# A change to a kernel

A Trainium2 kernel in Tile. Each change is traced through the code before it is run; then its result is given, and at the end why.

## The inputs

From the reference program:

~~~python
D_MODEL = 1024
BATCH = 1
SEQ = 1024
DEPTH = 2
MIX_WIDTH = D_MODEL
POOL_WIDTH = D_MODEL // 4
SG_WIDTH = D_MODEL // 4
SB_WIDTH = D_MODEL // 2
POOL_WINDOWS = (2, 4, 8, 16)
N_POOL_GROUPS = len(POOL_WINDOWS)
POOL_GW = POOL_WIDTH // N_POOL_GROUPS
CHUNK = 128
SG_HEADS = 4
SG_HD = SG_WIDTH // SG_HEADS
SB_HD = 64
SB_HEADS = SB_WIDTH // SB_HD
Q_BLOCK = 128
IN_COLS = POOL_WIDTH + 2 * SG_WIDTH + 3 * SB_WIDTH
D_FF = 4 * D_MODEL
EPS = 1e-6
kernel_name = "hybrid_pool_sgmlp_stickbreak_block"
_drawn_inputs = setup_inputs
def setup_inputs(seed: int = 0) -> dict:
    key = jax.random.key(seed)
    ks = jax.random.split(key, 16)
    f32 = jnp.float32
    nrm = lambda k, shape, s: jax.random.normal(k, shape, f32) * s
    return {
        "x": jax.random.normal(ks[0], (BATCH, SEQ, D_MODEL), f32),
        "norm1": 1.0 + nrm(ks[1], (DEPTH, D_MODEL), 0.02),
        "w_in": nrm(ks[2], (DEPTH, D_MODEL, IN_COLS), D_MODEL ** -0.5),
        "pool_w": nrm(ks[3], (DEPTH, N_POOL_GROUPS, POOL_GW, POOL_GW), POOL_GW ** -0.5),
        "pool_scale": 1.0 + nrm(ks[4], (DEPTH, POOL_WIDTH), 0.02),
        "sg_norm": 1.0 + nrm(ks[5], (DEPTH, SG_WIDTH), 0.02),
        "sg_w": nrm(ks[6], (DEPTH, SG_HEADS, CHUNK, CHUNK), 0.5 * CHUNK ** -0.5),
        "sg_b": 1.0 + nrm(ks[7], (DEPTH, SG_HEADS, CHUNK), 0.1),
        "w_out": nrm(ks[8], (DEPTH, MIX_WIDTH, D_MODEL), MIX_WIDTH ** -0.5),
        "norm2": 1.0 + nrm(ks[9], (DEPTH, D_MODEL), 0.02),
        "w_up": nrm(ks[10], (DEPTH, D_MODEL, D_FF), D_MODEL ** -0.5),
        "w_down": nrm(ks[11], (DEPTH, D_FF, D_MODEL), 0.5 * D_FF ** -0.5),
        "final_norm": 1.0 + nrm(ks[12], (D_MODEL,), 0.02),
    }
def setup_inputs(seed=0):
    import zlib
    import numpy as np
    out = dict(_drawn_inputs(seed))
    spreads = {}
    factors = {'norm1': 3.154, 'pool_scale': 6.15, 'sg_norm': 8.0, 'norm2': 4.087, 'final_norm': 2.892}
    for name, (base, spread) in spreads.items():
        noise = np.random.default_rng([zlib.crc32(name.encode()), seed]).standard_normal(out[name].shape)
        drawn = base * np.exp(spread * noise) if base else spread * noise
        out[name] = __import__('jax').numpy.asarray(drawn.astype(out[name].dtype))
    for name, factor in factors.items():
        out[name] = (out[name] * factor).astype(out[name].dtype)
    return out
~~~

## The kernel

This version passes the check below.

~~~python
from contextlib import ExitStack
import concourse.bass as bass
import concourse.tile as tile
from concourse import mybir
from concourse.masks import make_identity
F32 = mybir.dt.float32
F32R = mybir.dt.float32r
AF = mybir.ActivationFunctionType
ALU = mybir.AluOpType
PSUM = bass.MemoryType.PSUM
NOSYNC = mybir.DependencyClass.NoSync
P = 128
S = 1024
D = 1024
KT = D // P
CH = 512
NB = S // P
DEPTH = 2
NFT = 32
GRP = 4
NS = 4
NA = 8
NBIG = 4
BLK = (15, 11, 7, 3)
POOL_STEPS = 8
POOL_FROM = 22
PACED = 24
W_EARLY = 400
EVAC_EARLY = 400
TAIL = ((1, 0, 512), (0, 0, 256), (0, 256, 256))
OUT_POOL = (2, 5, 6)
EPS = 1e-6
WINDOWS = ((2, 4), (8, 16))
PADW = 16
GELU_A = 0.044715
GELU_B = 1.5957691216057308
ISQ = 0.125
C_N1 = 0
C_N2 = C_N1 + DEPTH * KT
C_NF = C_N2 + DEPTH * KT
C_PS = C_NF + KT
C_IC = C_PS + DEPTH * 2
C_END = C_IC + 2 * PADW
def trunk_kernel(tc, xT, w_in, w_out, w_up, w_down, pool_w, sgw, sgb, sgn, cst, outT):
    nc = tc.nc
    with ExitStack() as ctx:
        per = ctx.enter_context(tc.tile_pool(name="per", bufs=1))
        pps = ctx.enter_context(tc.tile_pool(name="pps", bufs=1, space=PSUM))
        ident = per.tile([P, P], F32, name="ident")
        make_identity(nc, ident)
        ones = per.tile([P, 2], F32, name="ones")
        nc.vector.memset(ones, 1.0)
        mhalf = per.tile([P, 4], F32, name="mhalf")
        nc.vector.memset(mhalf, -0.5)
        warm = per.tile([P, 2], F32, name="warm")
        nc.scalar.activation(warm, ones, AF.Sigmoid)
        cs = per.tile([P, C_END], F32, name="cs")
        nc.sync.dma_start(cs, cst)
        uid = [0]
        def nm(s):
            uid[0] += 1
            return f"{s}_{uid[0]}"
        def t512(tag, bufs, dt=F32, pool=None):
            return (pool or per).tile([P, CH], dt, tag=tag, name=nm(tag), bufs=bufs)
        def tmp():
            return t512("tmp", 4)
        def psj():
            return pps.tile([P, CH], F32, tag="pj", name=nm("pj"), bufs=2)
        misc = [None]
        def psm():
            return misc[0]()
        xh, xl, rbc, rst = {}, {}, {}, {}
        acc = {}
        def early(n):
            return tc.high_priority(offset=n)
        def split(hi, lo, src):
            nc.scalar.copy(hi, src)
            nc.vector.tensor_sub(lo, src, hi.bitcast(F32))
        def put_x(k, c, src, gain):
            g = cs[:, gain + k : gain + k + 1]
            h = t512("xh", 16, F32R)
            nc.scalar.activation(h, src, AF.Copy, scale=g)
            lo = t512("xl", 16, F32R)
            nc.vector.scalar_tensor_tensor(
                out=lo, in0=src, scalar=g, in1=h.bitcast(F32), op0=ALU.mult, op1=ALU.subtract
            )
            xh[k, c], xl[k, c] = h, lo
        def add_sq(k, c, src, two=None):
            if k == 0:
                acc[c] = []
            new = len(acc[c]) <= int(two is not None)
            if new:
                acc[c].append(t512("th", 2, F32, two) if acc[c] else t512("rbc", 3))
            a = acc[c][k % len(acc[c])]
            sq = a if new else tmp()
            if two is None or k % 2:
                nc.scalar.activation(sq, src, AF.Square)
            else:
                nc.gpsimd.tensor_mul(sq, src, src)
            if not new:
                (nc.vector if two is not None and k % 2 else nc.gpsimd).tensor_add(a, a, sq)
        def rms_col(c):
            rst[c] = inv_rms([[a[:, b * P : (b + 1) * P] for a in acc[c]] for b in range(4)])
        def inv_rms(blocks):
            ps = psm()
            n = len(blocks)
            for b, parts in enumerate(blocks):
                for i, a in enumerate(parts):
                    nc.tensor.matmul(ps[:, 2 * b : 2 * b + 2], a, ones, start=i == 0, stop=i == len(parts) - 1)
            r = per.tile([P, 4], F32, tag="rst", name=nm("rst"), bufs=4)
            nc.vector.tensor_scalar(
                out=r[:, 0:n], in0=ps[:, 0 : 2 * n].rearrange("p (b two) -> p b two", two=2)[:, :, 0],
                scalar1=1.0 / D, scalar2=EPS, op0=ALU.mult, op1=ALU.add,
            )
            nc.gpsimd.tensor_tensor(out=r[:, 0:n], in0=r[:, 0:n], in1=mhalf[:, 0:n], op=ALU.pow)
            return r
        def rms_row(c):
            rbc[c] = bcast(rst[c], 4)
        def bcast(r, n):
            pb = psm()
            for b in range(n):
                nc.tensor.matmul(pb[:, b * P : (b + 1) * P], r[:, b : b + 1].broadcast_to([P, P]), ident, start=True, stop=True)
            bc = t512("rbc", 3)
            nc.scalar.copy(bc[:, 0 : n * P], pb[:, 0 : n * P])
            return bc
        def rms(*cs_):
            for c in cs_:
                rms_col(c)
            for c in cs_:
                rms_row(c)
        def load_w(src, pool=None, tag="w", bufs=2):
            raw = per.tile([P, D], F32, tag="raw", name=nm("raw"), bufs=2)
            pool = pool or per
            h = pool.tile([P, D], F32R, tag=tag + "h", name=nm(tag + "h"), bufs=bufs)
            lo = pool.tile([P, D], F32R, tag=tag + "l", name=nm(tag + "l"), bufs=bufs)
            nc.sync.dma_start(raw, src)
            with early(W_EARLY):
                split(h, lo, raw)
            return h, lo
        pace = []
        def mm3(ps, wx, first, last):
            n = len(wx)
            for i, ((ah, al), (bh, bl)) in enumerate(wx):
                mm = nc.tensor.matmul(ps, ah, bh, start=first and i == 0, stop=False)
                if pace and first and i == 0:
                    tc.add_manual_dep(
                        mm.ins, pace.pop(), mybir.DependencyInfo(NOSYNC, mybir.DependencyReason.DATA), reason="pace"
                    )
                nc.tensor.matmul(ps, ah, bl, start=False, stop=False)
                nc.tensor.matmul(ps, al, bh, start=False, stop=last and i == n - 1)
        def proj(w, c, bank=None):
            ps = (bank or psj)()
            mm3(
                ps,
                [((w[0][:, k * P : (k + 1) * P], w[1][:, k * P : (k + 1) * P]), (xh[k, c], xl[k, c])) for k in range(KT)],
                True, True,
            )
            return ps
        def proj_tok(w2, c, o, out):
            for k in range(KT):
                xs_ = tuple(t[k, c][:, o * P : (o + 1) * P] for t in (xh, xl))
                ws_ = tuple(t[:, (k % 4) * 256 : (k % 4 + 1) * 256] for t in w2[k // 4])
                mm3(out, [(xs_, ws_)], k == 0, k == KT - 1)
        def tok_steps(w2, start, evac):
            bank = []
            def step(c, o):
                if o == 0:
                    start(c)
                if o % 2 == 0:
                    bank.append(psj())
                out = bank[-1][:, (o % 2) * 256 : (o % 2) * 256 + 256]
                proj_tok(w2, c, o, out)
                with early(EVAC_EARLY):
                    evac(c, o, out)
                if (c, o) == (0, 3):
                    prefetch()
            return [lambda c=c, o=o: step(c, o) for c in (1, 0) for o in range(4)]
        xd = ctx.enter_context(tc.tile_pool(name="xd", bufs=1, space=bass.MemoryType.DRAM))
        xres = {}
        for k in range(KT):
            for c in (1, 0):
                xres[0, k, c] = xT[k * P : (k + 1) * P, c * CH : (c + 1) * CH]
                xres[1, k, c] = xd.tile([P, CH], F32, tag=f"xd{k}{c}", name=f"xd_{k}_{c}")
        order = []
        for l in range(DEPTH):
            order += [w_in[l, i] for i in (4, 0, 12, 13, 5, 1, 6, 2, 14, 15, 7, 3, 8, 9, 16, 17, 10, 11)]
            order += [w_out[l, i] for i in (4, 5, 6, 7, 0, 1, 2, 3)]
            order += [w_up[l, i] for i in range(NFT)]
        ready = []
        def prefetch():
            if order:
                ready.append(load_w(order.pop(0)))
        def next_w(ahead=True):
            if not ready:
                prefetch()
            w = ready.pop(0)
            if ahead:
                prefetch()
            return w
        def next_two():
            return [next_w(False), next_w(False)]
        for l in range(DEPTH):
            yp = tc.tile_pool(name=f"yp{l}", bufs=1, side="right", reuse_waits="tile")
            yp_ = yp.__enter__()
            yatt, pa, xg, xu = {}, [], {}, {}
            arp = tc.tile_pool(name=f"ar{l}", bufs=1, side="right", reuse_waits="tile")
            ar = arp.__enter__()
            with (
                tc.tile_pool(name=f"at{l}", bufs=1, reuse_waits="tile") as at,
                tc.tile_pool(name=f"ap{l}", bufs=1, space=PSUM, reuse_waits="tile") as ap,
            ):
                misc[0] = lambda: ap.tile([P, CH], F32, tag="t", name=nm("t"), bufs=2)
                v2, kx, qh, ql = {}, {}, {}, {}
                HI = (slice(0, 64), slice(64, 128))
                LO = (slice(64, 128), slice(0, 64))
                def v_steps(hf):
                    w2 = []
                    def start(c):
                        if not w2:
                            w2.extend(next_two())
                        for pr in (2 * hf, 2 * hf + 1):
                            v2[pr, c] = (at if pr == 3 else ar).tile(
                                [P, 4, 2, P], F32R, tag=("v0", "v1", "v0", "v3")[pr], name=nm("v"), bufs=2
                            )
                    def evac(c, o, ps):
                        for i in range(2):
                            t = v2[2 * hf + i, c]
                            p3 = ps[:, i * P : (i + 1) * P].rearrange("p (h d) -> p h d", h=2)
                            sc = rst[c][:, o : o + 1]
                            nc.scalar.activation(t[:, o, :, 0:64], p3, AF.Copy, scale=sc)
                            nc.vector.scalar_tensor_tensor(
                                out=t[:, o, :, 64:128], in0=p3, scalar=sc,
                                in1=t[:, o, :, 0:64].bitcast(F32), op0=ALU.mult, op1=ALU.subtract,
                            )
                    return tok_steps(w2, start, evac)
                def k_evac(pr, c, ps):
                    t = tmp()
                    nc.vector.tensor_mul(t, ps, rbc[c])
                    for h in range(2):
                        kt = t512(f"kx{pr % 2}", 4, F32R, at if pr % 2 else ar)
                        nc.scalar.copy(kt[HI[h]], t[HI[h]])
                        nc.vector.tensor_sub(kt[LO[h]], t[HI[h]], kt[HI[h]].bitcast(F32))
                        kx[pr, h, c] = kt
                def q_evac(pr, c, ps):
                    t = tmp()
                    nc.vector.tensor_mul(t, ps, rbc[c])
                    qlo = t512("ql", 2, F32R, at)
                    for h in range(2):
                        qt = t512("qh", 4, F32R, at)
                        nc.scalar.copy(qt[HI[h]], t[HI[h]])
                        nc.gpsimd.tensor_scalar(
                            out=qt[LO[h]], in0=t[HI[h]], scalar1=1.0, scalar2=0.0, op0=ALU.mult, op1=ALU.add
                        )
                        nc.vector.tensor_sub(qlo[HI[h]], t[HI[h]], qt[HI[h]].bitcast(F32))
                        qh[pr, h, c] = qt
                    ql[pr, c] = qlo
                def qk_steps(pr):
                    w = []
                    def step(c, evac, new):
                        if new:
                            w.append(next_w())
                        ps = proj(w[-1], c)
                        with early(EVAC_EARLY):
                            evac(pr, c, ps)
                    return [
                        lambda c=c, evac=evac: step(c, evac, c == 1) for evac in (k_evac, q_evac) for c in (1, 0)
                    ]
                def sticks(pr, h, i):
                    c, o = divmod(i, 4)
                    qs = slice(o * P, (o + 1) * P)
                    prev, res = None, {}
                    for kc in ((0, 1) if c == 0 else (1,)):
                        lo = o * P if kc == c else 0
                        w = CH - lo
                        z = ap.tile([P, CH], F32, tag="z", name=nm("z"), bufs=3)
                        kt = kx[pr, h, kc]
                        nc.tensor.matmul(z[:, 0:w], qh[pr, h, c][:, qs], kt[:, lo:CH], start=True, stop=False)
                        mm = nc.tensor.matmul(z[:, 0:w], ql[pr, c][HI[h], qs], kt[HI[h], lo:CH], start=False, stop=True)
                        last_qk[0] = mm.ins.name
                        s = t512("s", NS, F32, at)
                        a = t512("a", NA, F32, at)
                        nc.scalar.activation(s[:, lo:CH], z[:, 0:w], AF.Sigmoid, scale=-ISQ)
                        nc.scalar.activation(a[:, lo:CH], z[:, 0:w], AF.Sigmoid, scale=ISQ)
                        if prev is None:
                            for t, fill in ((s, 1.0), (a, 0.0)):
                                nc.gpsimd.affine_select(
                                    out=t[:, lo : lo + P], in_=t[:, lo : lo + P], pattern=[[1, P]],
                                    compare_op=ALU.is_gt, fill=fill, base=0, channel_multiplier=-1,
                                )
                        else:
                            nc.gpsimd.tensor_mul(a[:, 0:1], a[:, 0:1], prev[:, CH - 1 : CH])
                        sl = s[:, lo:CH]
                        nc.vector.tensor_tensor_scan(
                            sl, sl, sl, 1.0 if prev is None else prev[:, CH - 1 : CH], ALU.mult, ALU.bypass
                        )
                        nc.gpsimd.tensor_mul(a[:, lo + 1 : CH], a[:, lo + 1 : CH], s[:, lo : CH - 1])
                        prev = s
                        res[kc] = a
                    return res
                def attend(pr, c, j, h, aw):
                    po = ap.tile([P, CH], F32, tag="av", name=nm("av"), bufs=1)
                    kbs = [2 * j + 1, 2 * j] + list(range(2 * j + 2, NB))
                    for u in range(0, len(kbs), 2):
                        pt = ap.tile([P, CH], F32, tag="t", name=nm("t"), bufs=2)
                        wd, spans = 0, []
                        for kb in kbs[u : u + 2]:
                            b0 = wd
                            for qq in range(2):
                                if kb < 2 * j + qq:
                                    continue
                                kc, ko = divmod(kb, 4)
                                nc.tensor.transpose(pt[:, wd : wd + P], aw[qq][kc][:, ko * P : (ko + 1) * P], ident)
                                wd += P
                            spans.append((kb, b0, wd))
                        th = t512("th", 2, F32R, at)
                        nc.scalar.copy(th[:, 0:wd], pt[:, 0:wd])
                        tl = t512("tl", 2, F32R, at)
                        nc.vector.tensor_sub(tl[:, 0:wd], pt[:, 0:wd], th[:, 0:wd].bitcast(F32))
                        for kb, b0, b1 in spans:
                            vv = v2[pr, kb // 4][:, kb % 4, h, :]
                            out = po[:, 0 : b1 - b0]
                            nc.tensor.matmul(out, vv, th[:, b0:b1], start=kb == kbs[0], stop=False)
                            nc.tensor.matmul(out, vv, tl[:, b0:b1], start=False, stop=kb == kbs[-1])
                    if (pr, c) not in yatt:
                        yatt[pr, c] = t512("y", 8, F32, yp_)
                    ysl = slice((j % 2) * 256, (j % 2) * 256 + 256)
                    yt = at.tile([P, 256], F32, tag="yt", name=nm("yt"), bufs=2)
                    nc.scalar.copy(yt[HI[h]], po[LO[h], 0:256])
                    nc.vector.tensor_add(yatt[pr, c][HI[h], ysl], po[HI[h], 0:256], yt[HI[h]])
                last_qk = [None]
                xs = {}
                def load_x(c, ks):
                    for k in ks:
                        xs[k, c] = t512(*(("a", NA) if len(xs) % 12 < 8 else ("s", NS)), F32, at)
                        nc.sync.dma_start(xs[k, c], xres[0, k, c])
                def use_x(c):
                    for k in range(KT):
                        put_x(k, c, xs[k, c], C_N1)
                    for k in range(KT):
                        add_sq(k, c, xs[k, c], at)
                if l == 0:
                    load_x(1, range(1))
                    prefetch()
                    load_x(1, range(1, 4))
                    prefetch()
                    load_x(1, range(4, 8))
                    use_x(1)
                    load_x(0, range(8))
                wkq = next_two()
                pkq = [ap.tile([P, CH], F32, tag="z", name=nm("z"), bufs=3) for _ in range(2)]
                for k in range(KT):
                    for w, ps in zip(wkq, pkq):
                        mm3(ps, [(tuple(t[:, k * P : (k + 1) * P] for t in w), (xh[k, 1], xl[k, 1]))], k == 0, k == KT - 1)
                if l == 0:
                    rms(1)
                    use_x(0)
                    rms(0)
                else:
                    rms(1, 0)
                k_evac(0, 1, pkq[0])
                q_evac(0, 1, pkq[1])
                units = [(pr, c, j, h) for pr in range(4) for c, j in ((1, 3), (1, 2), (0, 1), (0, 0)) for h in range(2)]
                fill = {}
                def spread(steps, lo, hi):
                    cost = [BLK[units[n][2]] for n in range(lo, hi)]
                    done, tot = 0, 0
                    for n in range(lo, hi):
                        tot += cost[n - lo]
                        upto = -(-len(steps) * tot // sum(cost))
                        fill.setdefault(n, []).extend(steps[done:upto])
                        done = upto
                vs = v_steps(0)
                def p0_step(i):
                    ps = proj(wkq[i], 0)
                    with early(EVAC_EARLY):
                        (k_evac, q_evac)[i](0, 0, ps)
                    prefetch()
                p0 = [lambda: p0_step(0), lambda: p0_step(1)]
                def pool_steps():
                    w = []
                    def step(i, c):
                        if c == 1:
                            w.append(next_w())
                            pa.append(ar.tile([P, S], F32, tag="v1", name=nm("pa"), bufs=2))
                        ps = proj(w[-1], c)
                        with early(EVAC_EARLY):
                            nc.vector.tensor_mul(pa[i][:, c * CH : (c + 1) * CH], ps, rbc[c])
                    return [lambda i=i, c=c: step(i, c) for i in range(2) for c in (1, 0)]
                def gate_v_steps():
                    w2 = []
                    def start(c):
                        if not w2:
                            w2.extend(next_two())
                        for hf in range(2):
                            xg[c, hf] = t512("kx0", 4, F32, ar)
                    def evac(c, o, ps):
                        nc.scalar.activation(
                            xg[c, o // 2][:, (o % 2) * 256 : (o % 2) * 256 + 256], ps, AF.Copy,
                            scale=rst[c][:, o : o + 1],
                        )
                    return tok_steps(w2, start, evac)
                def gate_u_steps():
                    w, t = [], []
                    def step(pr, c):
                        if c == 1:
                            w.append(next_w())
                            t.append(ar.tile([P, S], F32, tag="v0", name=nm("xu"), bufs=2))
                        xu[pr, c] = t[pr][:, c * CH : (c + 1) * CH]
                        ps = proj(w[-1], c)
                        with early(EVAC_EARLY):
                            nc.vector.tensor_mul(xu[pr, c], ps, rbc[c])
                    return [lambda pr=pr, c=c: step(pr, c) for pr in range(2) for c in (1, 0)]
                fill[0] = p0 + vs[0:4]
                fill[2] = vs[4:6]
                fill[3] = vs[6:8]
                spread(qk_steps(1), 4, 8)
                spread(qk_steps(2), 8, 16)
                vs = v_steps(1)
                fill[15] += vs[0:2]
                fill[16] = vs[2:4]
                spread(vs[4:8], 17, 20)
                spread(qk_steps(3), 19, 24)
                rest = pool_steps() + gate_v_steps() + gate_u_steps()
                spread(rest[0:POOL_STEPS], POOL_FROM, 32)
                pend = None
                for n, (pr, c, j, h) in enumerate(units):
                    aw = [sticks(pr, h, 2 * j + e) for e in range(2)]
                    if pend is not None:
                        attend(*pend)
                    for f in fill.get(n, ()):
                        if n >= PACED:
                            pace[:] = [last_qk[0]]
                        f()
                        pace.clear()
                    pend = (pr, c, j, h, aw)
                attend(*pend)
                for f in rest[POOL_STEPS:]:
                    f()
            pop = tc.tile_pool(name=f"po{l}", bufs=1, space=PSUM, reuse_waits="tile")
            pop_ = pop.__enter__()
            def pso():
                return pop_.tile([P, CH], F32, tag="po", name=nm("po"), bufs=4)
            def psg():
                return pop_.tile([P, CH], F32, tag="pg", name=nm("pg"), bufs=2)
            misc[0] = psg
            yq = tc.tile_pool(name=f"yq{l}", bufs=1, side="right", reuse_waits="tile")
            yq_ = yq.__enter__()
            yh, yl = {}, {}
            def split_y(half):
                for k in range(4):
                    for c in (1, 0):
                        if half == 1:
                            src = yatt[k, c]
                        elif k < 2:
                            src = pa[k][:, c * CH : (c + 1) * CH]
                        else:
                            src = xu[k - 2, c]
                        h, lo = t512("yh", 8, F32R, yq_), t512("yl", 8, F32R, yq_)
                        split(h, lo, src)
                        yh[4 * half + k, c], yl[4 * half + k, c] = h, lo
            def out_proj(half, evac):
                for mp in range(4):
                    w = next_w()
                    for me in range(2):
                        m = 2 * mp + me
                        for c in (1, 0):
                            ps = pso()
                            mm3(
                                ps,
                                [
                                    (
                                        tuple(t[:, (me * 4 + k) * P : (me * 4 + k + 1) * P] for t in w),
                                        (yh[4 * half + k, c], yl[4 * half + k, c]),
                                    )
                                    for k in range(4)
                                ],
                                True, True,
                            )
                            evac(m, c, ps)
            x1 = {}
            def first(m, c, ps):
                xr = tmp()
                nc.sync.dma_start(xr, xres[l, m, c])
                x1[m, c] = t512("xh", 16)
                nc.vector.tensor_add(x1[m, c], ps, xr)
            with tc.tile_pool(name=f"mx{l}", bufs=1, reuse_waits="tile") as mx:
                def big(dt=F32):
                    return mx.tile([P, S], dt, tag="big", name=nm("big"), bufs=NBIG)
                pw = tmp()[:, 0:256].rearrange("p (i d) -> p i d", i=2)
                nc.gpsimd.memset(pw, 0.0)
                for g in range(4):
                    r = slice((g % 2) * 64, (g % 2) * 64 + 64)
                    nc.sync.dma_start(pw[r, g // 2, r], pool_w[l, g])
                pwh = mx.tile([P, 2, P], F32R, name="pwh")
                nc.scalar.copy(pwh, pw)
                pwl = mx.tile([P, 2, P], F32R, name="pwl")
                nc.vector.tensor_sub(pwl, pw, pwh.bitcast(F32))
                for i in range(2):
                    a = pa[i]
                    cur, wdw = a, 1
                    sums = {}
                    while wdw < WINDOWS[i][1]:
                        rows = slice(64, 128) if 2 * wdw == WINDOWS[i][1] else slice(0, 128)
                        nx = big()
                        ln = S - wdw
                        nc.gpsimd.tensor_add(nx[rows, 0:ln], cur[rows, 0:ln], cur[rows, wdw:S])
                        nc.vector.tensor_copy(nx[rows, ln:S], cur[rows, ln:S])
                        cur = nx
                        wdw *= 2
                        sums[wdw] = cur
                    E0 = S - PADW
                    for e in range(2):
                        rows = slice(64 * e, 64 * e + 64)
                        win = WINDOWS[i][e]
                        sm = sums[win]
                        ic = cs[rows, C_IC + i * PADW : C_IC + (i + 1) * PADW]
                        nc.vector.tensor_mul(sm[rows, E0:S], sm[rows, E0:S], ic)
                        nc.vector.tensor_sub(a[rows, E0:S], sm[rows, E0:S], a[rows, E0:S])
                        nc.vector.scalar_tensor_tensor(
                            out=a[rows, 0:E0], in0=sm[rows, 0:E0], scalar=1.0 / win, in1=a[rows, 0:E0],
                            op0=ALU.mult, op1=ALU.subtract,
                        )
                    dh = big(F32R)
                    nc.scalar.copy(dh, a)
                    dl = big(F32R)
                    nc.vector.tensor_sub(dl, a, dh.bitcast(F32))
                    psc = cs[:, C_PS + 2 * l + i : C_PS + 2 * l + i + 1]
                    for c in (1, 0):
                        csl = slice(c * CH, (c + 1) * CH)
                        ps = psg()
                        mm3(ps, [((pwh[:, i, :], pwl[:, i, :]), (dh[:, csl], dl[:, csl]))], True, True)
                        nc.scalar.activation(a[:, csl], ps, AF.Copy, scale=psc)
                sw = tmp().rearrange("p (h t) -> p h t", h=4)
                nc.sync.dma_start(sw, sgw[l])
                nc.gpsimd.affine_select(
                    out=sw, in_=sw, pattern=[[0, 4], [-1, P]], compare_op=ALU.is_ge, fill=0.0,
                    base=0, channel_multiplier=1,
                )
                swh = mx.tile([P, 4, P], F32R, name="swh")
                nc.scalar.copy(swh, sw)
                swl = mx.tile([P, 4, P], F32R, name="swl")
                nc.vector.tensor_sub(swl, sw, swh.bitcast(F32))
                sb = mx.tile([P, 2, P], F32, name="sb")
                nc.sync.dma_start(sb, sgb[l])
                gn = mx.tile([P, 256], F32, name="gn")
                nc.sync.dma_start(gn, sgn[l].partition_broadcast(P))
                def gelu(dst, src, t):
                    nc.gpsimd.tensor_mul(t, src, src)
                    nc.gpsimd.tensor_scalar(out=t, in0=t, scalar1=GELU_A, scalar2=1.0, op0=ALU.mult, op1=ALU.add)
                    nc.gpsimd.tensor_mul(t, t, src)
                    nc.scalar.activation(t, t, AF.Sigmoid, scale=GELU_B)
                    nc.vector.tensor_mul(dst, src, t)
                for c in (1, 0):
                    t = big()
                    ss = mx.tile([P, 4], F32, tag="ss", name=nm("ss"), bufs=2)
                    for hf in range(2):
                        x = xg[c, hf]
                        th = t[:, hf * CH : (hf + 1) * CH]
                        gelu(x, x, th)
                        for o in range(2):
                            sl = slice(o * 256, (o + 1) * 256)
                            nc.scalar.activation(
                                th[:, sl], x[:, sl], AF.Square, accum_out=ss[:, 2 * hf + o : 2 * hf + o + 1]
                            )
                    nc.vector.tensor_scalar(out=ss, in0=ss, scalar1=1.0 / 256, scalar2=EPS, op0=ALU.mult, op1=ALU.add)
                    nc.gpsimd.tensor_tensor(out=ss, in0=ss, in1=mhalf, op=ALU.pow)
                    vh, vl = big(F32R), big(F32R)
                    for hf in range(2):
                        x = xg[c, hf]
                        for o in range(2):
                            sl = slice(o * 256, (o + 1) * 256)
                            nc.vector.scalar_tensor_tensor(
                                out=x[:, sl], in0=x[:, sl], scalar=ss[:, 2 * hf + o : 2 * hf + o + 1], in1=gn,
                                op0=ALU.mult, op1=ALU.mult,
                            )
                        split(vh[:, hf * CH : (hf + 1) * CH], vl[:, hf * CH : (hf + 1) * CH], x)
                    for pr in range(2):
                        u = xu[pr, c]
                        gelu(u, u, t512("gt", 3, F32, mx))
                        g = t512("gt", 3, F32, mx)
                        for b2 in range(2):
                            ps = psg()
                            for e in range(2):
                                o = 2 * b2 + e
                                vs = slice(o * 256 + pr * P, o * 256 + pr * P + P)
                                rhs = tuple(
                                    w_[:, 2 * pr : 2 * pr + 2, :].rearrange("p h t -> p (h t)") for w_ in (swh, swl)
                                )
                                mm3(ps[:, 256 * e : 256 * e + 256], [((vh[:, vs], vl[:, vs]), rhs)], True, True)
                            p4 = ps.rearrange("p (b h t) -> p b h t", b=2, h=2)
                            for h in range(2):
                                rows = slice(64 * h, 64 * h + 64)
                                nc.vector.tensor_add(
                                    g[rows, 256 * b2 : 256 * b2 + 256].rearrange("p (b t) -> p b t", b=2),
                                    p4[rows, :, h, :],
                                    sb[rows, pr, :].unsqueeze(1).broadcast_to([64, 2, P]),
                                )
                        nc.gpsimd.tensor_mul(u, u, g)
                split_y(1)
                out_proj(1, first)
            xap = tc.tile_pool(name=f"xa{l}", bufs=1, reuse_waits="tile")
            xap_ = xap.__enter__()
            xa = {}
            def second(m, c, ps):
                xa[m, c] = t512("xa", 16, F32, xap_)
                nc.vector.tensor_add(xa[m, c], ps, x1[m, c])
                put_x(m, c, xa[m, c], C_N2 + l * KT)
                add_sq(m, c, xa[m, c])
            split_y(0)
            out_proj(0, second)
            yq.__exit__(None, None, None)
            arp.__exit__(None, None, None)
            yp.__exit__(None, None, None)
            misc[0] = psg
            def finish(c, t, n, parts):
                nb = n // P
                bc = bcast(inv_rms([[a[:, b * P : (b + 1) * P] for a in parts] for b in range(nb)]), nb)[:, 0:n]
                per_dma = CH // n
                for k0 in range(0, KT, per_dma):
                    o = t512("xh", 16)
                    for e in range(per_dma):
                        k = k0 + e
                        x = xa[k, c][:, t : t + n]
                        oe = o[:, e * n : (e + 1) * n]
                        g = cs[:, C_NF + k : C_NF + k + 1]
                        if k % 8 in OUT_POOL:
                            nc.gpsimd.tensor_scalar(out=oe, in0=x, scalar1=g, scalar2=0.0, op0=ALU.mult, op1=ALU.add)
                            nc.gpsimd.tensor_mul(oe, oe, bc)
                        else:
                            nc.vector.scalar_tensor_tensor(out=oe, in0=x, scalar=g, in1=bc, op0=ALU.mult, op1=ALU.mult)
                    dst = outT[k0 * P : (k0 + per_dma) * P, c * CH + t : c * CH + t + n]
                    (nc.sync, nc.scalar)[k0 // per_dma % 2].dma_start(
                        dst.rearrange("(k p) t -> p k t", p=P), o.rearrange("p (k t) -> p k t", k=per_dma)
                    )
            with tc.tile_pool(name=f"ml{l}", bufs=1, reuse_waits="tile") as ml:
                rms(1, 0)
                for g in range(NFT // GRP):
                    last = g == NFT // GRP - 1
                    ah, al = {}, {}
                    for f in range(GRP):
                        w = next_w()
                        for c in (1, 0):
                            ps = proj(w, c, pso if (g, f) == (0, 1) else None)
                            r = tmp()
                            nc.vector.scalar_tensor_tensor(
                                out=r, in0=ps, scalar=0.0, in1=rbc[c], op0=ALU.max, op1=ALU.mult
                            )
                            h = t512("ah", 8, F32R, ml)
                            nc.scalar.activation(h, r, AF.Square)
                            nc.gpsimd.tensor_mul(r, r, r)
                            lo = t512("al", 8, F32R, ml)
                            nc.vector.tensor_sub(lo, r, h.bitcast(F32))
                            ah[f, c], al[f, c] = h, lo
                    wd = [load_w(w_down[l, g * GRP + f], ml, "d", 4) for f in range(GRP)]
                    if last and l == DEPTH - 1:
                        mcs = [(m, c, t, n) for c, t, n in TAIL for m in range(KT)]
                    else:
                        mcs = [(m, c, 0, CH) for m in range(KT) for c in (1, 0)]
                    for m, c, t, n in mcs:
                        ps = pso()[:, 0:n]
                        msl = slice(m * P, (m + 1) * P)
                        ts = slice(t, t + n)
                        mm3(
                            ps,
                            [((wd[f][0][:, msl], wd[f][1][:, msl]), (ah[f, c][:, ts], al[f, c][:, ts])) for f in range(GRP)],
                            True, True,
                        )
                        x = xa[m, c][:, ts]
                        nc.vector.tensor_add(x, ps, x)
                        if last and l < DEPTH - 1:
                            put_x(m, c, x, C_N1 + (l + 1) * KT)
                            nc.sync.dma_start(xres[l + 1, m, c], x)
                            add_sq(m, c, x)
                        elif last:
                            sq = t512("xl", 16, F32)[:, 0:n]
                            nc.scalar.activation(sq, x, AF.Square)
                            if m == 0:
                                sums = sq
                            elif m < KT - 1:
                                nc.gpsimd.tensor_add(sums, sums, sq)
                            else:
                                finish(c, t, n, (sums, sq))
            xap.__exit__(None, None, None)
            pop.__exit__(None, None, None)
def _layout(i):
    import numpy as np
    f = lambda a: np.ascontiguousarray(a)
    x = i["x"]
    w_in = i["w_in"]
    L = w_in.shape[0]
    def mtiles(w):
        r, c = w.shape[1:]
        return w.reshape(L, r // P, P, c // P, P).transpose(0, 3, 2, 1, 4).reshape(L, c // P, P, r)
    def vtiles(w):
        c = w.shape[2]
        return w.reshape(L, 2, 4, P, c // 256, 256).transpose(0, 4, 1, 3, 2, 5).reshape(L, c // 128, P, 1024)
    out = {}
    out["xT"] = f(x[0, ::-1].T)
    out["w_in"] = f(np.concatenate([
        mtiles(w_in[:, :, 768:1280]),
        mtiles(w_in[:, :, 1280:1792]),
        mtiles(w_in[:, :, 0:256]),
        mtiles(w_in[:, :, 256:512]),
        vtiles(w_in[:, :, 1792:2304]),
        vtiles(w_in[:, :, 512:768]),
    ], axis=1))
    wo = i["w_out"].reshape(L, 2, 4, P, 4, 2, P)
    out["w_out"] = f(wo.transpose(0, 1, 4, 3, 5, 2, 6).reshape(L, 8, P, 1024))
    out["w_up"] = f(mtiles(i["w_up"]))
    out["w_down"] = f(i["w_down"].reshape(L, NFT, P, D))
    out["pool_w"] = f(i["pool_w"])
    out["sgw"] = f(i["sg_w"][:, :, ::-1, ::-1].transpose(0, 3, 1, 2))
    sgb = i["sg_b"][:, :, ::-1].reshape(L, 2, 2, 1, P)
    out["sgb"] = f(np.broadcast_to(sgb, (L, 2, 2, 64, P)).transpose(0, 2, 3, 1, 4).reshape(L, P, 2, P))
    out["sgn"] = f(i["sg_norm"])
    col = lambda a: a.reshape(-1, P).T
    ic = np.empty((P, 2, PADW), np.float32)
    t = np.arange(PADW)[::-1] + 1
    for a in range(2):
        for e in range(2):
            ic[64 * e : 64 * e + 64, a] = 1.0 / np.minimum(t, WINDOWS[a][e])
    out["cst"] = f(np.concatenate([
        col(i["norm1"]), col(i["norm2"]), col(i["final_norm"]), col(i["pool_scale"]), ic.reshape(P, -1),
    ], axis=1))
    return out
def kernel(**inputs):
    import numpy as np
    import concourse.bacc as bacc
    from concourse.bass_utils import run_bass_kernel_spmd
    arrs = _layout({k: np.asarray(v) for k, v in inputs.items()})
    nc = bacc.Bacc("TRN2", target_bir_lowering=False, num_devices=1)
    arrays, args = {}, []
    for name, a in arrs.items():
        arrays[f"in_{name}"] = a
        args.append(nc.dram_tensor(f"in_{name}", a.shape, mybir.dt.from_np(a.dtype), kind="ExternalInput").ap())
    args.append(nc.dram_tensor("out_T", (D, S), F32, kind="ExternalOutput").ap())
    with tile.TileContext(nc, schedule_with_timeline_sim=True) as tc:
        trunk_kernel(tc, *args)
    r = run_bass_kernel_spmd(nc, [arrays], core_ids=[0])
    return r.results[0]["out_T"].T[::-1][None].copy()
~~~

## The check

Each version is built for the chip and then run in the instruction-level simulator with its race detector on. The run must end, and the outputs must be finite and agree with the reference within bounds. A version can fail by a data race, a semaphore race, a deadlock, NaN or inf, wrong values, a read of memory that it has not written, or a refusal by the build. The simulator fills memory that was never written with NaN and refuses most reads of bytes that still belong to an earlier tile. Tile gives a tile its slot at its first write; tiles of one tag take their slots in the order in which the code first writes them, while other ready work may be reordered; a deadlock over slots is found when the kernel is built.

## Change 1, to the kernel above

~~~diff
--- before.py
+++ after.py
@@ -213,6 +213,10 @@
                 v2, kx, qh, ql = {}, {}, {}, {}
                 HI = (slice(0, 64), slice(64, 128))
                 LO = (slice(64, 128), slice(0, 64))
+                for h in range(2):
+                    for c in (1, 0):
+                        ql[h, c] = at.tile([P, CH], F32R, name=nm("ql"))
+                        nc.gpsimd.memset(ql[h, c][LO[h]].bitcast(F32), 0.0)
                 def v_steps(hf):
                     w2 = []
                     def start(c):
@@ -244,16 +248,14 @@
                 def q_evac(pr, c, ps):
                     t = tmp()
                     nc.vector.tensor_mul(t, ps, rbc[c])
-                    qlo = t512("ql", 2, F32R, at)
                     for h in range(2):
                         qt = t512("qh", 4, F32R, at)
                         nc.scalar.copy(qt[HI[h]], t[HI[h]])
                         nc.gpsimd.tensor_scalar(
                             out=qt[LO[h]], in0=t[HI[h]], scalar1=1.0, scalar2=0.0, op0=ALU.mult, op1=ALU.add
                         )
-                        nc.vector.tensor_sub(qlo[HI[h]], t[HI[h]], qt[HI[h]].bitcast(F32))
+                        nc.vector.tensor_sub(ql[h, c][HI[h]], t[HI[h]], qt[HI[h]].bitcast(F32))
                         qh[pr, h, c] = qt
-                    ql[pr, c] = qlo
                 def qk_steps(pr):
                     w = []
                     def step(c, evac, new):
@@ -275,7 +277,7 @@
                         z = ap.tile([P, CH], F32, tag="z", name=nm("z"), bufs=3)
                         kt = kx[pr, h, kc]
                         nc.tensor.matmul(z[:, 0:w], qh[pr, h, c][:, qs], kt[:, lo:CH], start=True, stop=False)
-                        mm = nc.tensor.matmul(z[:, 0:w], ql[pr, c][HI[h], qs], kt[HI[h], lo:CH], start=False, stop=True)
+                        mm = nc.tensor.matmul(z[:, 0:w], ql[h, c][:, qs], kt[:, lo:CH], start=False, stop=True)
                         last_qk[0] = mm.ins.name
                         s = t512("s", NS, F32, at)
                         a = t512("a", NA, F32, at)
~~~

### Trace

1. Hunks in order.
   - Hunk 1 adds, per layer, four `[P, CH]` F32R tiles `ql[h, c]` in pool `at`, and a GpSimd memset of each one's `LO[h]` half.
   - Hunk 2 drops the rotating tag `ql` (2 buffers). `q_evac` now writes `ql[h, c][HI[h]]`, whatever `pr` is.
   - Hunk 3 makes the second score matmul contract 128 rows of `ql[h, c]` and `kt` instead of 64.

2. Is the wider contraction sound? For h=0, rows 0:64 hold the q residual and rows 64:128 hold zero. `k_evac` writes both `kt[HI[h]]` and `kt[LO[h]]`, so the added product is 0 times a finite k residual. For h=1 the halves swap. Both operands are SBUF F32R starting at partition 0, and the output stays in one bank. The values hold.

3. Are the memsets legal and ordered? GpSimd writes SBUF at partitions 64 or 0, 64 rows, and Tile tracks the later PE read of those bytes. How the builder treats a float32r matmul operand written through an F32 view is not shown, and the Trainium skill does not say. No finding rests on it.

4. Do the four tiles share a slot? No tag is passed, but `nm("ql")` gives distinct names, as with `name="ident"` and `name="ones"` in the one-buffer pool `per`. Read that way, four slots of 2048 B replace two: 8192 B against 4096 B.

5. The growth is 4096 B per partition, so the attention phase is added up.
   - `per`: tmp 8192, xh 32768, xl 32768, rbc 6144, raw 8192, wh 8192, wl 8192, together 104448. Small tiles: ident 512, cs 76*4=304, rst 4*16=64, ones 8, mhalf 16, warm 8, at least 912.
   - `yp`: y 8*2048=16384.
   - `ar`: v0 8192, v1 8192, kx0 8192, together 24576.
   - `at`, new: v3 8192, kx1 8192, qh 8192, ql 8192, s 8192, a 16384, th 4096, tl 4096, yt 2048, together 67584.

6. The large items give 104448+16384+24576+67584 = 212992 B. The Trainium skill's SBUF page gives 224 KiB active less 16 KiB of descriptor scratch, about 208 KiB, which is 212992 B. The small tiles push the sum to at least 213904, or about 214048 with 32-byte padding.

7. Are all these pools open together? `per` lives throughout; `yp_` and `ar` are entered before `at` and exit after `out_proj(0, second)`. Right-side placement gives no extra room. The old attention total was about 209952. The old peak is at `xa` with `yq`: 105504+16384+24576+32768+32768 = 212000, which fits with 992 B left. The count agrees with the passing code, and the new total does not fit.

8. Is `ql[h, c]` free when the next pair writes it? `qk_steps(1)` over units 4..7 has costs 11, 11, 15, 15, giving one step each. `q_evac(1, 0)` comes after unit 7's `sticks`, the last read for pair 0. That handover is in order.

9. Middle trip: `qk_steps(2)` over 8..15 has costs 3, 3, 7, 7, 11, 11, 15, 15, sum 72. The running `upto` is 1, 1, 1, 2, 2, 3, 4, 4. So `q_evac(2, 0)` is issued in unit 14, while unit 15 (pair 1, c=0, h=1) still reads `ql[1, 0]`. The old key `(pr, c)` kept that tile distinct. Now unit 15 depends on pair 2's residual.

10. Does this only give wrong numbers? `qt` for (2,1,0) needs a `qh` slot. The four slots hold (1,0,0), (1,1,0), (2,0,1), (2,1,1), and the needed one, (1,1,0), is released only after unit 15's last read. Unit 15 uses four `z` tiles (i=0,1 times kc=0,1) with `bufs=3`. The fourth needs an earlier `z` finished, whose second matmul waits for `ql[1, 0]`, whose subtract reads that new `qt`. This closes a slot cycle on every schedule.

11. Last trip: `qk_steps(3)` over 19..23 has costs 7, 11, 11, 15, 15, sum 59, and `upto` 1, 2, 2, 3, 4. The final q write follows unit 23's `sticks`, so only pair 2's c=0 write is early.

12. Two faults stand on the printed code: SBUF overflow by about 1 KiB during pool placement, and a slot cycle that scheduling would find. Scheduling comes at the exit of the TileContext, and placing the pools plausibly fails before that. The margin is thin and the limit is stated as approximate, so the deadlock is the alternative. The forecast is a build refusal for lack of SBUF space.

Verdict before the run: the build refuses it (chance of passing: 3 in 100).

### Result

The version was refused by the build.

~~~text
ValueError: Not enough space for pool "at0" with 66 kb per partition, max_allocated=0 in MemoryType.SB. There was 64.8125 kb per partition left
  Pool allocated at kernel.py:209
  line 740, in kernel: trunk_kernel(tc, *args)
  line 46, in trunk_kernel: with ExitStack() as ctx:
~~~

## Trying a fix

Steps 5 to 7 found it: "at0" needs 67584 B, the printed 66 kb, against 64.8125 kb, 66368 B, left: 1216 B short. One `s` buffer supplies 2048 B; the `load_x` cycle must follow. Steps 9 and 10 found the second fault: `qk_steps(2)` must end after unit 15.

~~~diff
--- before.py
+++ after.py
@@ -19,5 +19,5 @@
 NFT = 32
 GRP = 4
-NS = 4
+NS = 3
 NA = 8
 NBIG = 4
@@ -334,5 +334,5 @@
                 def load_x(c, ks):
                     for k in ks:
-                        xs[k, c] = t512(*(("a", NA) if len(xs) % 12 < 8 else ("s", NS)), F32, at)
+                        xs[k, c] = t512(*(("a", NA) if len(xs) % (NA + NS) < NA else ("s", NS)), F32, at)
                         nc.sync.dma_start(xs[k, c], xres[0, k, c])
                 def use_x(c):
@@ -417,5 +417,5 @@
                 fill[3] = vs[6:8]
                 spread(qk_steps(1), 4, 8)
-                spread(qk_steps(2), 8, 16)
+                spread(qk_steps(2), 12, 16)
                 vs = v_steps(1)
                 fill[15] += vs[0:2]
~~~

Pool `at` falls to 65536 B, 832 B under the space left. With three `s` buffers, each wait is for scan readers earlier in program order, so no slot cycle arises. Costs 11, 11, 15, 15 give `qk_steps(2)` one step per unit, its last after unit 15's `sticks`. The open risk is the F32 memset feeding a float32r matmul operand, which the space refusal may have hidden; it weighs heavily. Chance of passing: 62 in 100.

The patched version passed the check.

The pass, in the simulator and not on a chip, confirms that the space suffices, with every part of the change kept; no run tested the move to unit 12 alone. One `s` buffer and pair 2's steps in units 8 to 11 are given up, though only the last step came too early. "scan readers" is too narrow: GpSimd products, `put_x` and `add_sq` read those slots too. "must follow" is unproven, and "must end after unit 15" should say after that unit's `sticks`, since the last step still runs in unit 15.

## Why change 1 failed

A pool's bytes per partition must fit beside the pools still open. Here those are `per`, `yp0` and `ar0`, since `arp` and `yp` exit only after `out_proj(0, second)`. Before the change the two rotating `ql` buffers served both heads, half the rows each. That kept `at` at 63488 B, with 2880 B to spare.

On a chip. The build refuses this version, so no program exists and nothing reaches a chip.

The trace in hindsight. Steps 5 to 7 decided it. Step 6's estimate "about 214048 with 32-byte padding" may be 160 B low: if the limit is exactly 208 KiB, the message implies 214208 B against 212992 B, and the printed lines do not place those 160 B. On the same footing step 7's "fits with 992 B left" would be 832 B.

The result settles step 4's reading of four separate slots and step 12's guess that pool placement fails before scheduling. The patched version settles step 3 for the check, as it keeps the memsets through the F32 view.

The slot cycle of steps 9 and 10 holds against the code but was not run. The patched version lacks it: `spread(qk_steps(2), 12, 16)` puts pair 2's last q write after unit 15's `sticks`.

To carry over. When a change turns a rotating tag into separate tiles, or adds slots in a kernel whose SBUF is nearly full, add up every pool open at that point in bytes, small padded tiles included. Check also that a tile kept across trips is not rewritten, in the order of the code, before the last read of the earlier trip's values.
